# A change to a kernel

A Trainium2 kernel in raw Bass. Each change is traced through the code before it is run; then its result is given, and at the end why.

## The inputs

From the reference program:

~~~python
D_MODEL = 1024
BATCH = 1
SEQ = 1024
DEPTH = 1
DEC_BATCH = 8
DEC_SEQ = 16
PAST_LEN = 128
CHUNK = 64
W_A = 512
CONV_A_WIDTH = 3
N_HEADS = 4
HEAD_K = 128
HEAD_V = 128
W_QK = N_HEADS * HEAD_K
W_VV = N_HEADS * HEAD_V
W_QKV = 2 * W_QK + W_VV
CONV_QKV_WIDTH = 4
D_FF = 4 * D_MODEL
IN_SIZES = (W_A, W_A, W_A, W_QKV, W_VV, N_HEADS, N_HEADS, D_MODEL, D_MODEL)
IN_WIDTH = 3 * W_A + W_QKV + W_VV + 2 * N_HEADS + 2 * D_MODEL
EPS = 1e-6
kernel_name = "hybrid_stream_gconv_gdn_step"
_drawn_inputs = setup_inputs
def setup_inputs(seed: int = 0) -> dict:
    key = jax.random.key(seed)
    ks = jax.random.split(key, 24)
    f32 = jnp.float32
    nrm = lambda k, s, sc: jax.random.normal(k, s, f32) * sc
    dt = jnp.exp(jax.random.uniform(ks[10], (DEPTH, N_HEADS), f32, np.log(1e-3), np.log(1e-1)))
    return {
        "x_prompt": nrm(ks[0], (BATCH, SEQ, D_MODEL), 1.0),
        "x_sample": nrm(ks[1], (DEC_BATCH, DEC_SEQ, D_MODEL), 1.0),
        "state_conv_a": nrm(ks[2], (DEPTH, DEC_BATCH, CONV_A_WIDTH - 1, W_A), 1.0),
        "state_conv_qkv": nrm(ks[3], (DEPTH, DEC_BATCH, CONV_QKV_WIDTH - 1, W_QKV), 1.0),
        "state_delta": nrm(ks[4], (DEPTH, DEC_BATCH, N_HEADS, HEAD_K, HEAD_V), HEAD_K ** -0.5),
        "norm1_g": 1.0 + nrm(ks[5], (DEPTH, D_MODEL), 0.02),
        "w_in": nrm(ks[6], (DEPTH, D_MODEL, IN_WIDTH), D_MODEL ** -0.5),
        "conv_a_w": nrm(ks[7], (DEPTH, CONV_A_WIDTH, W_A), CONV_A_WIDTH ** -0.5),
        "w_a_out": nrm(ks[8], (DEPTH, W_A, D_MODEL), W_A ** -0.5),
        "conv_qkv_w": nrm(ks[9], (DEPTH, CONV_QKV_WIDTH, W_QKV), CONV_QKV_WIDTH ** -0.5),
        "a_log": jnp.log(jax.random.uniform(ks[11], (DEPTH, N_HEADS), f32, 1.0, 16.0)),
        "dt_bias": dt + jnp.log(-jnp.expm1(-dt)),
        "onorm_g": 1.0 + nrm(ks[12], (DEPTH, HEAD_V), 0.02),
        "w_b_out": nrm(ks[13], (DEPTH, W_VV, D_MODEL), W_VV ** -0.5),
        "w_o": nrm(ks[14], (DEPTH, D_MODEL, D_MODEL), D_MODEL ** -0.5),
        "norm2_g": 1.0 + nrm(ks[15], (DEPTH, D_MODEL), 0.02),
        "w_up": nrm(ks[16], (DEPTH, D_MODEL, D_FF), D_MODEL ** -0.5),
        "w_down": nrm(ks[17], (DEPTH, D_FF, D_MODEL), D_FF ** -0.5),
        "final_g": 1.0 + nrm(ks[18], (D_MODEL,), 0.02),
    }
def setup_inputs(seed=0):
    import zlib
    import numpy as np
    out = dict(_drawn_inputs(seed))
    spreads = {}
    factors = {'onorm_g': 8.0, 'norm2_g': 3.423, 'final_g': 2.896}
    for name, (base, spread) in spreads.items():
        noise = np.random.default_rng([zlib.crc32(name.encode()), seed]).standard_normal(out[name].shape)
        drawn = base * np.exp(spread * noise) if base else spread * noise
        out[name] = __import__('jax').numpy.asarray(drawn.astype(out[name].dtype))
    for name, factor in factors.items():
        out[name] = (out[name] * factor).astype(out[name].dtype)
    return out
~~~

## The kernel

This version passes the check below. Parts that the changes do not touch are left out, as marked.

~~~python
from contextlib import ExitStack
import numpy as np
import concourse.bass as bass
from concourse import mybir
ACT = mybir.ActivationFunctionType
ALU = mybir.AluOpType
F32 = mybir.dt.float32
F32R = mybir.dt.float32r
P = 128
D = 1024
KD = D // P
ROWS_P, STREAMS, SLEN = 1024, 8, 16
ROWS = ROWS_P + STREAMS * SLEN
RT = ROWS // P
# ... lines 15 to 18 left out
H = 4
WQKV = 1536
TQ = WQKV // P
# ... lines 22 to 27 left out
EPS = 1e-6
LEVELS = 7
LEVELS_S = 4
NEG = -1.0e30
C_ID, C_ONE, C_INC, C_NEG, C_STR, C_BLK, C_LEV = 0, 128, 256, 512, 768, 1024, 1152
C_SEQ = C_LEV + LEVELS * P
C_SEL = C_SEQ + STREAMS
C_END = C_SEL + 2 * H
# ... lines 36 to 42 left out
    same = (i // SLEN) == (j // SLEN)
    for n, block in enumerate((np.ones((P, P), bool), same)):
# ... lines 45 to 69 left out
def build(nc, x_prompt, x_sample, state_conv_a, state_conv_qkv, state_delta, norm1_g, w_in, conv_a_w,
          w_a_out, conv_qkv_w, a_log, dt_bias, onorm_g, w_b_out, w_o, norm2_g, w_up, w_down, final_g,
          table, y_prompt, y_sample, p_conv_a, p_conv_qkv, p_delta, s_conv_a, s_conv_qkv, s_delta):
    mem = Memory(nc)
    n_names = [0]
    def at(name, shape, dt, offset):
        n_names[0] += 1
        return nc.alloc_sbuf_tensor_at(f"{name}_{n_names[0]}", shape, dt, offset=offset)
    with ExitStack() as stack:
        ps = stack.enter_context(nc.psum_tensor("ps", [P, 8, 512], F32))
# ... lines 80 to 85 left out
        con = keep("con", C_END)
        vec = keep("vec", V_END)
        ba = keep("ba", RT, 2 * H)
        stat = keep("stat", 4, RT)
        half = keep("half", 80)
        hist_q = keep("hist_q", TQ, STREAMS * 3)
        hist_a = keep("hist_a", TA, STREAMS * 2)
        xn_hi = at("xn_hi", [P, KD, ROWS], F32R, mem.xn)
        xn_lo = at("xn_lo", [P, KD, ROWS], F32R, mem.xn + KD * ROWS * 4)
        rows = at("rows", [P, RT, D], F32, mem.h)
        qkv = at("qkv", [P, 3 * H, ROWS], F32, mem.q)
        ident = con[:, C_ID:C_ID + P]
        ones = con[:, C_ONE:C_ONE + P]
# ... lines 99 to 108 stand in the diff
        b.branch_a(w_in)
        b.states_out(3, TA, p_conv_a, s_conv_a)
        b.merge("a", w_in, w_a_out)
        b.recycle()
        b.close(w_o, x_prompt, x_sample, norm2_g, w_up, w_down, final_g, y_prompt, y_sample)
class Builder:
    def __init__(self, nc, stack, ps, at, mem, con, vec, ba, stat, half, hist_q, hist_a, xn_hi, xn_lo,
                 rows, qkv, ident, ones):
        self.nc, self.stack, self.ps, self.at, self.mem = nc, stack, ps, at, mem
        self.con, self.vec, self.ba, self.stat, self.half = con, vec, ba, stat, half
        self.hist_q, self.hist_a, self.xn_hi, self.xn_lo = hist_q, hist_a, xn_hi, xn_lo
        self.rows, self.qkv, self.ident, self.ones = rows, qkv, ident, ones
        self.n_sems, self.live = 0, []
    def sems(self, *names):
        self.n_sems += 1
        made = [self.nc.alloc_semaphore(name=f"{n}_{self.n_sems}") for n in names]
        self.live += made
        return made
    def recycle(self):
        self.nc.clear_and_free_semaphores(self.live)
        self.live = []
        self.nc.all_engine_barrier()
    def three(self, s):
        return self.ps[:, 3 * s:3 * s + 3, 0:NW]
    def product(self, out_set, k_tiles, w_hi, w_lo, x_hi, x_lo):
        nc = self.nc
        for g in range(NT):
            rows = slice(g * NW, (g + 1) * NW)
            for k in range(k_tiles):
                for n, (w, x) in enumerate(((w_hi, x_hi), (w_hi, x_lo), (w_lo, x_hi))):
                    last = nc.tensor.matmul(self.ps[:, 3 * out_set + g, 0:NW], w(k), x[:, k, rows],
# ... lines 140 to 146 stand in the diff
        t, q, h = self.mem.t, self.mem.q, self.mem.h
        raw, hi, lo = self.ring(2, t, t + 8192)
        tile_at = lambda f: q + f * ROWS * 4
# ... lines 150 to 152 left out
        gain = self.at("gain1", [P, D], F32, tile_at(8))
        scaled = [self.at("scaled0", [P, D], F32, tile_at(8) + 4096), self.at("scaled1", [P, D], F32, tile_at(8) + 8192)]
        junk = self.at("junk", [P, D], F32, tile_at(8) + 12288)
        w8 = self.at("w8", [P, KD, 2 * H], F32, tile_at(6))
        w8_hi = self.at("w8_hi", [P, KD, 2 * H], F32R, tile_at(6) + 256)
        w8_pad = self.at("w8_pad", [P, KD, P], F32R, tile_at(7))
        ba_rows = self.at("ba_rows", [4 * H, ROWS], F32, tile_at(5))
        vrow = self.at("vrow", [V_END, P], F32, tile_at(2))
# ... lines 161 to 168 stand in the diff
        v_turned, v_moved, w8_cleared, w8_split, ba_done, ba_moved, ba_turned, ba_out = self.sems(
            "v_turned", "v_moved", "w8_cleared", "w8_split", "ba_done", "ba_moved", "ba_turned", "ba_out")
        hi_done, lo_done, unit_done, pre_done, cleared, conv, tanh_done, out_done = self.sems(
            "hi_done", "lo_done", "unit_done", "pre_done", "cleared", "conv", "tanh_done", "out_done")
# ... lines 173 to 188 left out
        with nc.Block() as block:
            @block.sync
            def _(sp):
# ... lines 192 to 203 left out
                sp.dma_start(gain[:, :], norm1_g.to_broadcast([P, D])).then_inc(gain_in, 16)
                sp.dma_start(self.con[:, 0:C_INC], table[:, 0:C_INC]).then_inc(ident_in, 16)
# ... lines 206 to 212 left out
                for col, src in ((V_G1, norm1_g.rearrange("l (f p) -> (l f) p", p=P)),
# ... lines 214 to 216 left out
                                 (V_ON, onorm_g)):
                    sp.dma_start(vrow[col:col + src.shape[0], :], src).then_inc(loaded, 16)
                sp.dma_start(qrow[:, :], state_conv_qkv.rearrange("l s t c -> (l s t) c")).then_inc(loaded, 16)
                sp.dma_start(arow[:, :], state_conv_a.rearrange("l s t c -> (l s t) c")).then_inc(loaded, 16)
# ... lines 221 to 226 stand in the diff
                    act.wait_ge(x_in[group_of[r]], 16)
                    if r:
                        act.wait_ge(squared, r)
                    nc.scalar.activation(junk[:, :], self.rows[:, r, :], ACT.Square,
                                         accum_out=stat[:, 0, r:r + 1]).then_inc(squared, 1)
# ... lines 232 to 256 left out
                def squash(tile):
                    act.wait_ge(conv, STEPS * tile + 5)
# ... lines 259 to 264 stand in the diff
                rounded(0)
                square(2)
                split(1)
                rounded(1)
                square(3)
# ... lines 270 to 294 left out
                nc.scalar.copy(ba_rows[:, 2 * NW:ROWS], ps[0:4 * H, 6, 0:NW]).then_inc(ba_moved, 1)
                squash(0)
                squash(1)
                for tile in range(2, TQ):
                    if tile + 1 < TQ:
                        split(tile + 1)
# ... lines 301 to 306 stand in the diff
                nc.gpsimd.memset(pre[1][:, 0:3], 0.0).then_inc(cleared, 1)
                nc.gpsimd.memset(w8_pad[:, :, :].bitcast(F32), 0.0).then_inc(w8_cleared, 1)
                pool.wait_ge(half_set, 2)
                for r in range(RT):
# ... lines 311 to 316 stand in the diff
                    dve.wait_ge(squared, r + 1)
                    nc.vector.tensor_scalar(stat[:, 1, r:r + 1], stat[:, 0, r:r + 1], 1.0 / D, EPS,
                                            ALU.mult, ALU.add).then_inc(mean, 1)
                def scale(r):
# ... lines 321 to 325 left out
                    nc.vector.scalar_tensor_tensor(scaled[r % 2][:, :], self.rows[:, r, :], stat[:, 2, r:r + 1],
                                                   gain[:, :], ALU.mult, ALU.mult).then_inc(scaled_ok, 1)
                def left(r):
                    for x in range(2):
                        dve.wait_ge(n_hi, 2 * r + x + 1)
                        at = (slice(None), slice(4 * x, 4 * x + 4), slice(r * P, (r + 1) * P))
                        nc.vector.tensor_tensor(self.xn_lo[at], ps[:, t_bank(r) + x, :].rearrange("p (k c) -> p k c", c=P),
                                                self.xn_hi[at].bitcast(F32), ALU.subtract).then_inc(n_lo, 1)
# ... lines 334 to 336 left out
                def convolve(tile, between):
# ... lines 338 to 343 left out
                    if tile:
                        dve.wait_ge(out_done, 2 * tile)
# ... lines 346 to 350 left out
                    tail = self.tail[:, tile, :]
# ... lines 352 to 358 left out
                    nc.vector.scalar_tensor_tensor(out[:, 0:ROWS_P], th[:, 0:ROWS_P], 1.0,
                                                   acc[:, 0:ROWS_P], ALU.add, ALU.mult).then_inc(out_done, 1)
                    nc.vector.scalar_tensor_tensor(
                        out[:, ROWS_P:ROWS].rearrange("p (s t) -> p s t", t=SLEN),
                        streams(th)[:, :, 0:SLEN], 1.0, streams(acc)[:, :, 0:SLEN],
                        ALU.add, ALU.mult).then_inc(out_done, 1)
                nc.vector.memset(self.half[:, 0:44], -0.5).then_inc(half_set, 1)
                nc.vector.memset(self.half[:, 44:80], 0.5).then_inc(half_set, 1)
# ... lines 367 to 384 left out
                nc.vector.tensor_tensor(w8_pad[:, :, 2 * H:4 * H], w8[:, :, :], w8_hi[:, :, :].bitcast(F32),
                                        ALU.subtract).then_inc(w8_split, 1)
                dve.wait_ge(v_moved, 2)
                rest(2)
                convolve(0, None)
                convolve(1, 3)
# ... lines 391 to 398 stand in the diff
                    pe.wait_ge(scaled_ok, r + 1)
                    if r >= 2:
                        pe.wait_ge(n_lo, 2 * r - 2)
                    for k in range(KD):
                        last = nc.tensor.transpose(ps[:, t_bank(r) + k // 4, k % 4 * P:(k % 4 + 1) * P],
                                                   scaled[r % 2][:, k * P:(k + 1) * P], self.ident)
                    last.then_inc(turned, 1)
                def unit(tile, g, ks=range(KD)):
# ... lines 407 to 414 left out
                    for k in ks:
                        x_at, w = slice(g * NW, (g + 1) * NW), slice(k * P, (k + 1) * P)
                        for m, (y, x) in enumerate(((hi, self.xn_hi), (hi, self.xn_lo), (lo, self.xn_hi))):
                            last = nc.tensor.matmul(ps[:, bank(tile, g), 0:NW], y[:, s, w], x[:, k, x_at],
# ... lines 419 to 424 stand in the diff
                r = 3
                for g in range(2):
                    for tile in range(2):
                        unit(tile, g, range(4))
                        if r < RT:
                            turn(r)
# ... lines 431 to 435 left out
                pe.wait_ge(loaded, 16 * 8)
# ... lines 437 to 455 left out
                for tile in range(2, TQ):
                    for g in range(NT):
                        unit(tile, g)
                    if tile == 2:
                        pe.wait_ge(ba_moved, 2)
                        for r in range(RT):
# ... lines 462 to 467 stand in the diff
        lo = self.at("w_lo", [P, slots, 1024], F32R, split_at + slots * 4096)
        return raw, hi, lo
    def round_hi(self, raw, hi, slot, hi_done):
        self.nc.scalar.copy(hi[:, slot, :], raw[:, slot, :]).then_inc(hi_done, 1)
    def take_lo(self, raw, hi, lo, slot, lo_done):
        self.nc.vector.tensor_tensor(lo[:, slot, :], raw[:, slot, :], hi[:, slot, :].bitcast(F32),
                                     ALU.subtract).then_inc(lo_done, 1)
    def states_out(self, width, tiles, prompt_out, sample_out):
        nc, ps = self.nc, self.ps
        n = width - 1
        m = n * (1 + STREAMS)
        back = self.at("state_rows", [m, tiles * P], F32, self.mem.t)
        turned, copied, stored = self.sems("turned", "copied", "stored")
        per = 4
        with nc.Block() as block:
            @block.tensor
            def _(pe):
                for f in range(tiles):
                    last = nc.tensor.transpose(ps[0:m, f // per, f % per * P:(f % per + 1) * P],
                                               self.tail[:, f, 0:m], self.ident)
                last.then_inc(turned, 1)
            @block.vector
            def _(dve):
                dve.wait_ge(turned, 1)
                nc.vector.tensor_copy(back[:, :].rearrange("p (b c) -> p b c", c=per * P),
                                      ps[0:m, 0:tiles // per, 0:per * P]).then_inc(copied, 1)
            @block.sync
            def _(sp):
                sp.wait_ge(copied, 1)
# ... lines 497 to 615 stand in the diff
        signals = ("ngc", "sg", "gb", "kk", "pq", "ktr", "vtr", "dif", "dec", "egb", "kks", "fm", "ft", "pt", "kt", "vp",
# ... lines 617 to 622 stand in the diff
        part = lambda which, n: qkv[:, which * H:(which + 1) * H, n * P:(n + 1) * P]
        kind = lambda n: int(n == SAMPLE)
        last_level = lambda n: (LEVELS_S if n == SAMPLE else LEVELS) - 1
        idb = con[:, None, C_ID:C_ID + P].to_broadcast([P, H, P])
        per_row = lambda name, n: v[name][:, n, :, None].to_broadcast([P, H, P])
        table = lambda col, n: con[:, None, col + kind(n) * P:col + (kind(n) + 1) * P].to_broadcast([P, H, P])
# ... lines 629 to 635 left out
        def of(n):
            return lanes[n % 2], sem[n % 2], n // 2, 4 * (n % 2)
# ... lines 638 to 643 stand in the diff
                sp.dma_start(p_delta[0, 0].rearrange("h k v -> k h v"), state[:, :, :]).then_inc(stored, 16)
                for h in range(H):
                    sp.wait_ge(s_out, 2 * h + 2)
                    sp.dma_start(s_delta[0, :, h].rearrange("s k v -> k s v"), s_all[:, h, :, :]).then_inc(stored, 16)
                sp.wait_ge(stored, 16 * (H + 1))
            @block.gpsimd
            def _(pool):
                mul = lambda out, x, y: nc.gpsimd.tensor_tensor(out, x, y, ALU.mult)
                def tables(n):
                    b, s, c, _ = of(n)
# ... lines 654 to 659 left out
                    mul(b["ft"][:, :, :], table(C_STR, n), per_row("sigma", n)).then_inc(s["sg"], 1)
                def decayed(n):
                    b, s, c, _ = of(n)
# ... lines 663 to 670 left out
                def rooted(n):
                    b, s, c, _ = of(n)
                    pool.wait_ge(s["osq"], c + 1)
# ... lines 674 to 698 left out
            def _(act):
# ... lines 700 to 717 left out
                def squares(n):
                    b, s, c, z = of(n)
                    act.wait_ge(s["o"], c + 1)
                    if n:
                        act.wait_ge(sem[(n - 1) % 2]["sq"], H * ((n - 1) // 2 + 1))
                    for h in range(H):
                        nc.scalar.activation(junk[:, h, :], bank(z + 1)[:, h, :], ACT.Square,
                                             accum_out=v["osum"][:, n, h:h + 1]).then_inc(s["sq"], 1)
# ... lines 726 to 758 left out
            def _(dve):
# ... lines 760 to 818 left out
                def mean(n):
                    b, s, c, z = of(n)
                    dve.wait_ge(s["sq"], H * (c + 1))
                    nc.vector.scalar_tensor_tensor(v["osq"][:, n, :], v["osum"][:, n, :], 1.0 / P, v["q_eps"][:, n, :],
                                                   ALU.mult, ALU.add).then_inc(s["osq"], 1)
# ... lines 824 to 826 left out
                    tensor(b["on"][:, :, :], bank(z + 1), per_row("f", n), ALU.mult).then_inc(s["on"], 1)
                def spread(h):
                    ww = lanes[SAMPLE % 2]["ww"]
                    tensor(qkv[:, H + h, 0:STREAMS * P].rearrange("p (s c) -> p s c", c=P),
                           ww[:, h, None, :].to_broadcast([P, STREAMS, P]),
                           con[:, C_SEQ:C_SEL, None].to_broadcast([P, STREAMS, P]), ALU.mult).then_inc(wx_done, 1)
# ... lines 833 to 845 left out
                for period in PERIODS:
# ... lines 847 to 852 left out
                        factors(B)
                    if valid(A):
# ... lines 855 to 860 stand in the diff
                    if valid(A):
                        masked(A, 6)
# ... lines 863 to 892 left out
            def _(pe):
                mm, turn = nc.tensor.matmul, nc.tensor.transpose
# ... lines 895 to 964 left out
                def state_rows(n):
# ... lines 966 to 1023 left out
                for period in PERIODS:
# ... lines 1025 to 1029 left out
                    if valid(B):
                        key_products(B)
                    if valid(A):
# ... lines 1033 to 1038 stand in the diff
                        level_begin(A, 5)
                    if valid(B):
                        level_zero(B)
# ... lines 1042 to 1076 left out
    def gate_o(self, w_in):
        nc, ps = self.nc, self.ps
# ... lines 1079 to 1089 left out
        with nc.Block() as block:
            @block.sync
            def _(sp):
                for u in range(H):
                    if u >= 2:
                        sp.wait_ge(lo_done, u - 1)
                    sp.dma_start(raw[:, u % 2, :].rearrange("p (k c) -> p k c", c=P),
                                 cols[:, :, COL_Z + u * P:COL_Z + (u + 1) * P]).then_inc(raw_ready[u % 2], 16)
            @block.scalar
            def _(act):
                for u in range(H + 1):
                    if u < H:
                        act.wait_ge(raw_ready[u % 2], 16 * (u // 2) + 16)
                        if u >= 2:
                            act.wait_ge(projected, u - 1)
                        self.round_hi(raw, hi, u % 2, hi_done)
                    if u:
                        f = u - 1
                        act.wait_ge(projected, f + 1)
                        if f:
                            act.wait_ge(silu, f)
                        nc.scalar.activation(wide(th[:, :]), self.three(f % 2), ACT.Tanh, scale=0.5).then_inc(tanh_done, 1)
                        act.wait_ge(z_free, f + 1)
                        nc.scalar.activation(self.y_hi[:, f, :], gated[:, :], ACT.Copy, scale=0.5).then_inc(y_hi_done, 1)
            @block.vector
            def _(dve):
# ... lines 1116 to 1134 left out
            def _(pe):
                for u in range(H):
                    pe.wait_ge(lo_done, u + 1)
                    if u >= 2:
                        pe.wait_ge(silu, u - 1)
                    self.product(u % 2, KD, lambda k: hi[:, u % 2, k * P:(k + 1) * P],
                                 lambda k: lo[:, u % 2, k * P:(k + 1) * P], self.xn_hi, self.xn_lo
                                 ).then_inc(projected, 1)
    def merge(self, branch, w_in, w_out):
        nc, ps = self.nc, self.ps
# ... lines 1145 to 1151 left out
        prod = self.at("gated_y", [P, ROWS], F32, self.mem.t + 24576)
# ... lines 1153 to 1164 left out
        with nc.Block() as block:
            @block.sync
            def _(sp):
                def loads(i):
                    for s in (0, 2, 1):
                        if later(i):
                            sp.wait_ge(lo_done[s], i)
                        if s < 2:
                            dst = raw[:, s, :].rearrange("p (k c) -> p k c", c=P)
                            src = cols[:, :, bass.ds(i * (2 * P) + (col + s * P), P)]
                        else:
                            dst = raw[:, s, :].rearrange("p (k c) -> p k c", c=2 * P)
                            src = outs[:, :, bass.ds(i * (2 * P), 2 * P)]
                        sp.dma_start(dst, src).then_inc(raw_ready[s], 16)
                for i in range(N):
                    loads(i)
            @block.scalar
            def _(act):
# ... lines 1183 to 1206 left out
            def _(dve):
# ... lines 1208 to 1235 left out
            def _(pe):
# ... lines 1237 to 1253 left out
    def branch_a(self, w_in):
        nc, ps = self.nc, self.ps
# ... lines 1256 to 1263 left out
        self.tail = self.at("tail_a", [P, TA, 18], F32, self.mem.v + 2 * 4736 + 4608)
# ... lines 1265 to 1284 left out
        with nc.Block() as block:
            @block.sync
            def _(sp):
                for u in range(U):
                    if u >= 2:
                        sp.wait_ge(lo_done, u - 1)
                    c = COLS[u % 3] + u // 3 * P
                    sp.dma_start(raw[:, u % 2, :].rearrange("p (k c) -> p k c", c=P),
                                 cols[:, :, c:c + P]).then_inc(raw_ready[u % 2], 16)
            @block.scalar
            def _(act):
# ... lines 1296 to 1313 left out
            def _(dve):
# ... lines 1315 to 1349 left out
            def _(pe):
                for u in range(U):
                    pe.wait_ge(lo_done, u + 1)
                    if u >= 2:
                        f, kind = (u - 2) // 3, (u - 2) % 3
                        pe.wait_ge((c_out, u_in, out)[kind], (f + 1, 3 * f + 3, 3 * f + 3)[kind])
                    self.product(u % 2, KD, lambda k: hi[:, u % 2, k * P:(k + 1) * P],
                                 lambda k: lo[:, u % 2, k * P:(k + 1) * P], self.xn_hi, self.xn_lo
                                 ).then_inc(projected, 1)
    def close(self, w_o, x_prompt, x_sample, norm2_g, w_up, w_down, final_g, y_prompt, y_sample):
        nc, ps, stat = self.nc, self.ps, self.stat
# ... lines 1361 to 1377 left out
        junk = self.at("junk", [P, D], F32, raw_at + 12288)
        assert raw_at + 4 * 4096 + ROWS * 4 <= self.mem.h, (raw_at + 4 * 4096 + ROWS * 4, self.mem.h)
        x_first, x_in = self.sems("x_first", "x_in")
        gain_in, mix_hi, mix_lo, wo_done, added, squared, mean, rooted, scaled_ok = self.sems(
# ... lines 1382 to 1384 left out
        hi_done, lo_done, up_done, relu_done, relu_sq, a_hi_done, a_lo_done, down_done, summed = self.sems(
# ... lines 1386 to 1389 left out
        up = w_up[0].rearrange("(k p) c -> p k c", p=P)
# ... lines 1391 to 1500 left out
            def _(pool):
                for r in range(RT):
                    pool.wait_ge(mean, r + 1)
                    nc.gpsimd.tensor_tensor(stat[:, 2, r:r + 1], stat[:, 1, r:r + 1], self.half[:, 0:1],
                                            ALU.pow).then_inc(rooted, 1)
                for r in range(RT):
                    pool.wait_ge(f_mean, r + 1)
                    nc.gpsimd.tensor_tensor(stat[:, 2, r:r + 1], stat[:, 1, r:r + 1], self.half[:, 0:1],
                                            ALU.pow).then_inc(f_rooted, 1)
# ... lines 1510 to 1611 left out
                def turn(r):
                    pe.wait_ge(scaled_ok, r + 1)
                    if r >= 2:
                        pe.wait_ge(n_lo, 2 * r - 2)
                    for k in range(KD):
                        last = nc.tensor.transpose(ps[:, t_bank(r) + k // 4, k % 4 * P:(k % 4 + 1) * P],
                                                   scaled[:, k * P:(k + 1) * P], self.ident)
                    last.then_inc(turned, 1)
# ... lines 1620 to 1722 left out
~~~

## The check

Each version is built for the chip and then run in the instruction-level simulator with its race detector on. The run must end, and the outputs must be finite and agree with the reference within bounds. A version can fail by a data race, a semaphore race, a deadlock, NaN or inf, wrong values, a read of memory that it has not written, or a refusal by the build. The simulator fills memory that was never written with NaN and refuses most reads of bytes that still belong to an earlier tile.

## Change 1, to the kernel above

~~~diff
--- before.py
+++ after.py
@@ -99,10 +99,8 @@
         b = Builder(nc, stack, ps, at, mem, con, vec, ba, stat, half, hist_q, hist_a, xn_hi, xn_lo,
                     rows, qkv, ident, ones)
         b.front(table, norm1_g, norm2_g, conv_qkv_w, conv_a_w, onorm_g, state_conv_qkv, state_conv_a,
-                x_prompt, x_sample, w_in)
-        b.states_out(4, TQ, p_conv_qkv, s_conv_qkv)
-        b.recycle()
-        b.delta(a_log, dt_bias, state_delta, p_delta, s_delta)
+                x_prompt, x_sample, w_in, a_log, dt_bias)
+        b.delta(state_delta, p_delta, s_delta, p_conv_qkv, s_conv_qkv)
         b.recycle()
         b.gate_o(w_in)
         b.merge("b", w_in, w_b_out)
@@ -140,7 +138,7 @@
                                             start=(k == 0 and n == 0), stop=(k == k_tiles - 1 and n == 2))
         return last
     def front(self, table, norm1_g, norm2_g, conv_qkv_w, conv_a_w, onorm_g, state_conv_qkv, state_conv_a,
-              x_prompt, x_sample, w_in):
+              x_prompt, x_sample, w_in, a_log, dt_bias):
         nc, ps, stat = self.nc, self.ps, self.stat
         L, S0 = padded(4)
         A = L - 3
@@ -161,8 +159,12 @@
         qrow = self.at("qrow", [STREAMS * 3, WQKV], F32, tile_at(2) + 512)
         arow = self.at("arow", [STREAMS * 2, WA], F32, tile_at(2) + 512 + 6144)
         self.tail = self.at("tail_q", [P, TQ, 27], F32, h + 20000)
+        square_of = [self.at(f"square{n}", [P, ROWS], F32, h + 9472 + n * ROWS * 4) for n in range(2)]
+        v, alog, dtb, ea, gseq, egls = self.gate_tables()
         x_in = self.sems(*(f"x_in{n}" for n in range(5)))
         raw_ready = self.sems("raw_ready0", "raw_ready1")
+        gates_in, k_squared, summed, gate_act, gate_dve, gate_pe, root_done = self.sems(
+            "gates_in", "k_squared", "summed", "gate_act", "gate_dve", "gate_pe", "root_done")
         ident_in, gain_in, loaded, w8_in, half_set = self.sems("ident_in", "gain_in", "loaded", "w8_in", "half_set")
         squared, mean, rooted, scaled_ok, turned, n_hi, n_lo = self.sems(
             "squared", "mean", "rooted", "scaled_ok", "turned", "n_hi", "n_lo")
@@ -221,6 +223,10 @@
                 sp.dma_start(self.con[:, C_INC:C_END], table[:, C_INC:C_END]).then_inc(loaded, 16)
                 for tile in range(2, TQ):
                     load(tile)
+                    if tile == 3:
+                        sp.wait_ge(scaled_ok, RT)
+                        sp.dma_start(alog[:, :], a_log.to_broadcast([P, H])).then_inc(gates_in, 16)
+                        sp.dma_start(dtb[:, :], dt_bias.to_broadcast([P, H])).then_inc(gates_in, 16)
             @block.scalar
             def _(act):
                 def square(r):
@@ -259,6 +265,11 @@
                     if tile:
                         act.wait_ge(out_done, 2 * tile)
                     nc.scalar.activation(th[:, 0:A], acc[:, 0:A], ACT.Tanh, scale=0.5).then_inc(tanh_done, 1)
+                def squares(f):
+                    act.wait_ge(out_done, 2 * f + 2)
+                    if f >= 2:
+                        act.wait_ge(summed, f - 1)
+                    nc.scalar.activation(square_of[f % 2][:, :], self.qkv[:, f, :], ACT.Square).then_inc(k_squared, 1)
                 square(0)
                 square(1)
                 split(0)
@@ -301,6 +312,25 @@
                     for g in range(NT):
                         evacuate(tile, g)
                     squash(tile)
+                    if tile == 2:
+                        squares(0)
+                    if tile <= 2 * H:
+                        squares(tile - 1)
+                    if tile == 3:
+                        act.wait_ge(gates_in, 32)
+                        nc.scalar.activation(ea[:, :], alog[:, :], ACT.Exp).then_inc(gate_act, 1)
+                        act.wait_ge(ba_out, 1)
+                        nc.scalar.activation(v["tb"][:, :, :], self.ba[:, :, 0:H], ACT.Tanh, scale=0.5).then_inc(gate_act, 1)
+                        act.wait_ge(gate_dve, 3)
+                        nc.scalar.activation(v["y"][:, :, :], v["ax"][:, :, :], ACT.Exp, scale=-1.0).then_inc(gate_act, 1)
+                    if tile == 9:
+                        act.wait_ge(gate_dve, 22)
+                        nc.scalar.activation(v["eg"][:, :, :], v["gc"][:, :, :], ACT.Exp).then_inc(gate_act, 1)
+                        nc.scalar.activation(v["ekt"][:, :, :], v["glc"][:, :, :], ACT.Exp).then_inc(gate_act, 1)
+                        nc.scalar.activation(v["egl"][:, :, :], ps[:, 6, 64:64 + RT * H].rearrange("p (r c) -> p r c", c=H),
+                                             ACT.Exp).then_inc(gate_act, 1)
+                        nc.scalar.activation(egls[:, :, :], ps[:, 6, 128:128 + STREAMS * H].rearrange("p (r c) -> p r c", c=H),
+                                             ACT.Exp).then_inc(gate_act, 1)
             @block.gpsimd
             def _(pool):
                 nc.gpsimd.memset(pre[0][:, 0:3], 0.0).then_inc(cleared, 1)
@@ -311,6 +341,10 @@
                     pool.wait_ge(mean, r + 1)
                     nc.gpsimd.tensor_tensor(stat[:, 2, r:r + 1], stat[:, 1, r:r + 1], self.half[:, 0:1],
                                             ALU.pow).then_inc(rooted, 1)
+                pool.wait_ge(gate_dve, 24)
+                nc.gpsimd.tensor_tensor(v["root"][:, :, :], v["k_eps"][:, :, :],
+                                        self.half[:, 44:80].rearrange("p (r c) -> p r c", c=H),
+                                        ALU.pow).then_inc(root_done, 1)
             @block.vector
             def _(dve):
                 def mean_of(r):
@@ -391,8 +425,52 @@
                 dve.wait_ge(ba_turned, 1)
                 nc.vector.tensor_copy(self.ba[:, :, :],
                                       ps[:, 4, 0:RT * 2 * H].rearrange("p (r c) -> p r c", c=2 * H)).then_inc(ba_out, 1)
+                vv, tt_, ts_, stt = nc.vector, nc.vector.tensor_tensor, nc.vector.tensor_scalar, nc.vector.scalar_tensor_tensor
+                al = {k: a[:, :, :] for k, a in v.items()}
+                n = [0]
+                def step(ins):
+                    n[0] += 1
+                    ins.then_inc(gate_dve, 1)
+                    dve.wait_ge(gate_dve, n[0])
                 for tile in range(2, TQ):
                     convolve(tile, tile + 2 if tile + 2 < TQ else None)
+                    if tile == 2:
+                        dve.wait_ge(gates_in, 32)
+                        dve.wait_ge(ba_out, 1)
+                        step(tt_(al["xa"], self.ba[:, :, H:2 * H], dtb[:, None, :].to_broadcast([P, RT, H]), ALU.add))
+                        step(ts_(al["sp"], al["xa"], -1.0, None, ALU.mult))
+                        step(tt_(al["ax"], al["xa"], al["sp"], ALU.max))
+                    if tile == 4:
+                        dve.wait_ge(gate_act, 3)
+                        step(ts_(al["den"], al["y"], 2.0, None, ALU.add))
+                        step(vv.reciprocal(al["rec"], al["den"]))
+                        step(tt_(al["sr"], al["y"], al["rec"], ALU.mult))
+                        step(tt_(al["s2"], al["sr"], al["sr"], ALU.mult))
+                        step(ts_(al["poly"], al["s2"], 1.0 / 17, None, ALU.mult))
+                        for k in (15, 13, 11, 9, 7, 5, 3):
+                            step(stt(al["poly"], al["poly"], 1.0 / k, al["s2"], ALU.add, ALU.mult))
+                        step(stt(al["sp"], al["poly"], 1.0, al["sr"], ALU.add, ALU.mult))
+                        step(ts_(al["xa"], al["xa"], 0.0, -0.5, ALU.max, ALU.mult))
+                        step(tt_(al["sp"], al["xa"], al["sp"], ALU.subtract))
+                        step(stt(al["g"], al["sp"], 2.0, ea[:, None, :].to_broadcast([P, RT, H]), ALU.mult, ALU.mult))
+                        assert n[0] == 19, n
+                        step(tt_(gseq[:, :, :], self.con[:, C_SEQ:C_SEL, None].to_broadcast([P, STREAMS, H]),
+                                 v["g"][:, RT - 1, None, :].to_broadcast([P, STREAMS, H]), ALU.mult))
+                    if tile == 8:
+                        dve.wait_ge(gate_pe, 1)
+                        step(vv.tensor_copy(al["gc"], ps[:, 6, 0:RT * H].rearrange("p (r c) -> p r c", c=H)))
+                        step(tt_(al["glc"], ps[:, 6, 64:64 + RT * H].rearrange("p (r c) -> p r c", c=H), al["gc"],
+                                 ALU.subtract))
+                        step(ts_(al["beta"], al["tb"], 0.5, 0.5, ALU.mult, ALU.add))
+                    if tile == 10:
+                        dve.wait_ge(summed, 2 * H)
+                        sums = ps[:, 5, 0:2 * H * RT].rearrange("p (h r) -> p r h", r=RT)
+                        step(ts_(al["k_eps"], sums[:, :, H:2 * H], 4 * EPS, None, ALU.add))
+                        step(ts_(al["q_eps"], sums[:, :, 0:H], 4 * EPS, P * EPS, ALU.add, ALU.mult))
+                        step(vv.reciprocal(al["rk2"], al["k_eps"]))
+                        step(tt_(al["sigma"], al["beta"], al["rk2"], ALU.mult))
+                dve.wait_ge(root_done, 1)
+                step(ts_(al["vr"], al["root"], 0.5, None, ALU.mult))
             @block.tensor
             def _(pe):
                 def turn(r):
@@ -419,6 +497,12 @@
                                                     start=(k == 0 and m == 0), stop=(k == KD - 1 and m == 2))
                     if ks[-1] == KD - 1:
                         last.then_inc(unit_done, 1)
+                def sums(f):
+                    pe.wait_ge(k_squared, f + 1)
+                    for r in range(RT):
+                        last = nc.tensor.matmul(ps[:, 5, f * RT + r:f * RT + r + 1], square_of[f % 2][:, r * P:(r + 1) * P],
+                                                self.con[:, C_ONE:C_ONE + 1], start=True, stop=True)
+                    last.then_inc(summed, 1)
                 pe.wait_ge(ident_in, 16)
                 for r in range(3):
                     turn(r)
@@ -462,6 +546,34 @@
                             last = nc.tensor.matmul(ps[:, 4, r * 2 * H:(r + 1) * 2 * H], ba_rows[:, r * P:(r + 1) * P],
                                                     self.con[0:4 * H, C_SEL:C_SEL + 2 * H], start=True, stop=True)
                         last.then_inc(ba_turned, 1)
+                    if 3 <= tile < 3 + 2 * H:
+                        sums(tile - 3)
+                    if tile == 7:
+                        pe.wait_ge(gate_dve, 20)
+                        mm, con = nc.tensor.matmul, self.con
+                        gp = v["g"][:, 0:RT - 1, :].rearrange("p r c -> p (r c)")
+                        gs = v["g"][:, RT - 1, :]
+                        a, b = H * (RT - 1), H * RT
+                        mm(ps[:, 6, 0:a], con[:, C_INC:C_INC + P], gp, start=True, stop=True)
+                        mm(ps[:, 6, a:b], con[:, C_INC + P:C_INC + 2 * P], gs, start=True, stop=True)
+                        mm(ps[:, 6, 64:64 + a], self.ones, gp, start=True, stop=True)
+                        mm(ps[:, 6, 64 + a:64 + b], con[:, C_BLK:C_BLK + P], gs, start=True, stop=True)
+                        mm(ps[:, 6, 128:128 + STREAMS * H], self.ones, gseq[:, :, :].rearrange("p s c -> p (s c)"),
+                           start=True, stop=True).then_inc(gate_pe, 1)
+    def gate_tables(self):
+        at = [self.mem.h + RT * D * 4 - 4544]
+        def small(name, *free):
+            a = self.at(name, [P, *free], F32, at[0])
+            at[0] += -(-int(np.prod(free)) * 4 // 32) * 32
+            return a
+        names = ("tb", "beta", "xa", "ax", "y", "den", "rec", "sr", "s2", "poly", "sp", "g", "gc", "eg", "glc", "ekt",
+                 "egl", "k_eps", "rk2", "sigma", "root", "vr", "q_eps", "osq", "f", "osum")
+        v = {n: small(n, RT, H) for n in names}
+        alog, dtb, ea = small("alog", H), small("dtb", H), small("ea", H)
+        gseq, egls = small("gseq", STREAMS, H), small("egls", STREAMS, H)
+        assert at[0] <= self.mem.h + RT * D * 4, at[0] - self.mem.h
+        self.gates, self.egls = v, egls
+        return v, alog, dtb, ea, gseq, egls
     def ring(self, slots, raw_at, split_at):
         raw = self.at("w_raw", [P, slots, 1024], F32, raw_at)
         hi = self.at("w_hi", [P, slots, 1024], F32R, split_at)
@@ -497,119 +609,25 @@
                 sp.dma_start(prompt_out.rearrange("l b t c -> (l b t) c"), back[0:n, :]).then_inc(stored, 16)
                 sp.dma_start(sample_out.rearrange("l s t c -> (l s t) c"), back[n:m, :]).then_inc(stored, 16)
                 sp.wait_ge(stored, 32)
-    def delta(self, a_log, dt_bias, state_delta, p_delta, s_delta):
-        nc, ps, con, ba = self.nc, self.ps, self.con, self.ba
+    def delta(self, state_delta, p_delta, s_delta, conv_prompt, conv_sample):
         at, t = self.at, [self.mem.t]
         def small(name, *free):
             a = at(name, [P, *free], F32, t[0])
             t[0] += -(-int(np.prod(free)) * 4 // 32) * 32
             return a
-        names = ("tb", "beta", "xa", "ax", "y", "den", "rec", "sr", "s2", "poly", "sp", "g", "gc", "eg", "glc", "ekt",
-                 "egl", "k_eps", "rk2", "sigma", "root", "vr", "q_eps", "osq", "f", "osum")
-        v = {n: small(n, RT, H) for n in names}
-        alog, dtb, ea = small("alog", H), small("dtb", H), small("ea", H)
-        gseq, egls = small("gseq", STREAMS, H), small("egls", STREAMS, H)
-        s_all = small("s_all", H, STREAMS, P)
-        state, sd, junk = small("state", H, P), small("sd", H, P), small("junk", H, P)
-        square = [at(f"square{n}", [P, ROWS], F32, t[0] + n * ROWS * 4) for n in range(2)]
         lanes = []
         for n in range(2):
             b = {k: small(f"{k}{n}", H, P) for k in ("dec", "ft", "egb", "kt", "vp", "pt", "qg", "kg", "ti", "tt")}
             b["yy"], b["ww"], b["on"] = b["egb"], b["ti"], b["vp"]
             lanes.append(b)
-        assert t[0] <= self.mem.h + RT * D * 4, (t[0] - self.mem.h)
-        (loaded, squared, summed, act_done, dve_done, pool_done, pe_done) = self.sems(
-            "loaded", "squared", "summed", "act_done", "dve_done", "pool_done", "pe_done")
-        with nc.Block() as block:
-            @block.sync
-            def _(sp):
-                sp.dma_start(alog[:, :], a_log.to_broadcast([P, H])).then_inc(loaded, 16)
-                sp.dma_start(dtb[:, :], dt_bias.to_broadcast([P, H])).then_inc(loaded, 16)
-            @block.scalar
-            def _(act):
-                for f in range(2 * H):
-                    if f >= 2:
-                        act.wait_ge(summed, f - 1)
-                    nc.scalar.activation(square[f % 2][:, :], self.qkv[:, f, :], ACT.Square).then_inc(squared, 1)
-                nc.scalar.activation(v["tb"][:, :, :], ba[:, :, 0:H], ACT.Tanh, scale=0.5).then_inc(act_done, 1)
-                act.wait_ge(loaded, 32)
-                nc.scalar.activation(ea[:, :], alog[:, :], ACT.Exp).then_inc(act_done, 1)
-                act.wait_ge(dve_done, 3)
-                nc.scalar.activation(v["y"][:, :, :], v["ax"][:, :, :], ACT.Exp, scale=-1.0).then_inc(act_done, 1)
-                act.wait_ge(pe_done, 1)
-                act.wait_ge(dve_done, 22)
-                nc.scalar.activation(v["eg"][:, :, :], v["gc"][:, :, :], ACT.Exp).then_inc(act_done, 1)
-                nc.scalar.activation(v["ekt"][:, :, :], v["glc"][:, :, :], ACT.Exp).then_inc(act_done, 1)
-                nc.scalar.activation(v["egl"][:, :, :], ps[:, 2, 0:RT * H].rearrange("p (r c) -> p r c", c=H),
-                                     ACT.Exp).then_inc(act_done, 1)
-                nc.scalar.activation(egls[:, :, :], ps[:, 3, 0:STREAMS * H].rearrange("p (r c) -> p r c", c=H),
-                                     ACT.Exp).then_inc(act_done, 1)
-            @block.gpsimd
-            def _(pool):
-                pool.wait_ge(dve_done, 24)
-                nc.gpsimd.tensor_tensor(v["root"][:, :, :], v["k_eps"][:, :, :],
-                                        self.half[:, 44:80].rearrange("p (r c) -> p r c", c=H),
-                                        ALU.pow).then_inc(pool_done, 1)
-            @block.vector
-            def _(dve):
-                n = [0]
-                def step(ins):
-                    n[0] += 1
-                    ins.then_inc(dve_done, 1)
-                    dve.wait_ge(dve_done, n[0])
-                vv, tt_, ts_, stt = nc.vector, nc.vector.tensor_tensor, nc.vector.tensor_scalar, nc.vector.scalar_tensor_tensor
-                al = {k: a[:, :, :] for k, a in v.items()}
-                dve.wait_ge(loaded, 32)
-                step(tt_(al["xa"], ba[:, :, H:2 * H], dtb[:, None, :].to_broadcast([P, RT, H]), ALU.add))
-                step(ts_(al["sp"], al["xa"], -1.0, None, ALU.mult))
-                step(tt_(al["ax"], al["xa"], al["sp"], ALU.max))
-                dve.wait_ge(act_done, 3)
-                step(ts_(al["den"], al["y"], 2.0, None, ALU.add))
-                step(vv.reciprocal(al["rec"], al["den"]))
-                step(tt_(al["sr"], al["y"], al["rec"], ALU.mult))
-                step(tt_(al["s2"], al["sr"], al["sr"], ALU.mult))
-                step(ts_(al["poly"], al["s2"], 1.0 / 17, None, ALU.mult))
-                for k in (15, 13, 11, 9, 7, 5, 3):
-                    step(stt(al["poly"], al["poly"], 1.0 / k, al["s2"], ALU.add, ALU.mult))
-                step(stt(al["sp"], al["poly"], 1.0, al["sr"], ALU.add, ALU.mult))
-                step(ts_(al["xa"], al["xa"], 0.0, -0.5, ALU.max, ALU.mult))
-                step(tt_(al["sp"], al["xa"], al["sp"], ALU.subtract))
-                step(stt(al["g"], al["sp"], 2.0, ea[:, None, :].to_broadcast([P, RT, H]), ALU.mult, ALU.mult))
-                assert n[0] == 19, n
-                step(tt_(gseq[:, :, :], con[:, C_SEQ:C_SEL, None].to_broadcast([P, STREAMS, H]),
-                         v["g"][:, RT - 1, None, :].to_broadcast([P, STREAMS, H]), ALU.mult))
-                dve.wait_ge(pe_done, 1)
-                step(vv.tensor_copy(al["gc"], ps[:, 1, 0:RT * H].rearrange("p (r c) -> p r c", c=H)))
-                step(tt_(al["glc"], ps[:, 2, 0:RT * H].rearrange("p (r c) -> p r c", c=H), al["gc"], ALU.subtract))
-                dve.wait_ge(act_done, 1)
-                step(ts_(al["beta"], al["tb"], 0.5, 0.5, ALU.mult, ALU.add))
-                dve.wait_ge(summed, 2 * H)
-                sums = ps[:, 0, 0:2 * H * RT].rearrange("p (h r) -> p r h", r=RT)
-                step(ts_(al["k_eps"], sums[:, :, H:2 * H], 4 * EPS, None, ALU.add))
-                step(ts_(al["q_eps"], sums[:, :, 0:H], 4 * EPS, P * EPS, ALU.add, ALU.mult))
-                step(vv.reciprocal(al["rk2"], al["k_eps"]))
-                step(tt_(al["sigma"], al["beta"], al["rk2"], ALU.mult))
-                dve.wait_ge(pool_done, 1)
-                step(ts_(al["vr"], al["root"], 0.5, None, ALU.mult))
-            @block.tensor
-            def _(pe):
-                for f in range(2 * H):
-                    pe.wait_ge(squared, f + 1)
-                    for r in range(RT):
-                        last = nc.tensor.matmul(ps[:, 0, f * RT + r:f * RT + r + 1], square[f % 2][:, r * P:(r + 1) * P],
-                                                con[:, C_ONE:C_ONE + 1], start=True, stop=True)
-                    last.then_inc(summed, 1)
-                pe.wait_ge(dve_done, 20)
-                gp = v["g"][:, 0:RT - 1, :].rearrange("p r c -> p (r c)")
-                gs = v["g"][:, RT - 1, :]
-                nc.tensor.matmul(ps[:, 1, 0:H * (RT - 1)], con[:, C_INC:C_INC + P], gp, start=True, stop=True)
-                nc.tensor.matmul(ps[:, 1, H * (RT - 1):H * RT], con[:, C_INC + P:C_INC + 2 * P], gs, start=True, stop=True)
-                nc.tensor.matmul(ps[:, 2, 0:H * (RT - 1)], self.ones, gp, start=True, stop=True)
-                nc.tensor.matmul(ps[:, 2, H * (RT - 1):H * RT], con[:, C_BLK:C_BLK + P], gs, start=True, stop=True)
-                nc.tensor.matmul(ps[:, 3, 0:STREAMS * H], self.ones, gseq[:, :, :].rearrange("p s c -> p (s c)"),
-                                 start=True, stop=True).then_inc(pe_done, 1)
-        self.delta_lanes(v, egls, s_all, state, sd, junk, lanes, state_delta, p_delta, s_delta)
-    def delta_lanes(self, v, egls, s_all, state, sd, junk, lanes, state_delta, p_delta, s_delta):
+        s_all = at("s_all", [P, H, STREAMS, P], F32, t[0])
+        t[0] = self.mem.h + 22016
+        state, sd, junk = small("state", H, P), small("sd", H, P), small("junk", H, P)
+        assert t[0] <= self.mem.h + RT * D * 4 - 4544
+        self.delta_lanes(self.gates, self.egls, s_all, state, sd, junk, lanes, state_delta, p_delta, s_delta,
+                         conv_prompt, conv_sample)
+    def delta_lanes(self, v, egls, s_all, state, sd, junk, lanes, state_delta, p_delta, s_delta,
+                    conv_prompt, conv_sample):
         nc, ps, con, qkv = self.nc, self.ps, self.con, self.qkv
         SAMPLE = RT - 1
         gain = self.vec[:, V_ON:V_ON + 1]
@@ -617,6 +635,9 @@
                    "kg", "qg", "x", "yy", "t0", "tr", "tt", "p", "ti", "fin", "tl", "ks", "rr", "u", "ww", "o", "s",
                    "sq", "osq", "f", "on", "otr", "oout")
         sem = [dict(zip(signals, self.sems(*(f"{s}{n}_done" for s in signals)))) for n in range(2)]
+        tails_turned, tails_out, tails_stored = self.sems("tails_turned", "tails_out", "tails_stored")
+        M_TAIL = 3 * (1 + STREAMS)
+        tails = self.at("state_rows", [M_TAIL, WQKV], F32, self.mem.t + 2 * 10 * 2048)
         state_done, sd_done, s_in, zeroed, wx_done, s_halves, s_decay_d, s_decay_p, s_out, stored = self.sems(
             "state_done", "sd_done", "s_in", "zeroed", "wx_done", "s_halves", "s_decay_d", "s_decay_p", "s_out", "stored")
         bank = lambda n: ps[:, n, :].rearrange("p (h c) -> p h c", c=P)
@@ -638,6 +659,10 @@
         with nc.Block() as block:
             @block.sync
             def _(sp):
+                sp.wait_ge(tails_out, 1)
+                sp.dma_start(conv_prompt.rearrange("l b t c -> (l b t) c"), tails[0:3, :]).then_inc(tails_stored, 16)
+                sp.dma_start(conv_sample.rearrange("l s t c -> (l s t) c"), tails[3:M_TAIL, :]).then_inc(tails_stored, 16)
+                sp.wait_ge(tails_stored, 32)
                 for h in range(H):
                     sp.dma_start(s_all[:, h, :, :], state_delta[0, :, h].rearrange("s k v -> k s v")).then_inc(s_in, 16)
                 sp.wait_ge(state_done, RT - 1)
@@ -855,6 +880,10 @@
                         masked(A, 5)
                     if valid(B):
                         first(B)
+                        if B == 0:
+                            dve.wait_ge(tails_turned, 1)
+                            nc.vector.tensor_copy(tails[:, :].rearrange("p (b c) -> p b c", c=512),
+                                                  ps[0:M_TAIL, 4:7, :]).then_inc(tails_out, 1)
                         keys(B)
                         masked(B, 1)
                         values(B)
@@ -1033,6 +1062,12 @@
                         level_end(A, 4)
                     if valid(B):
                         query_products(B)
+                    if B == 0:
+                        for f in range(TQ):
+                            last = turn(ps[0:M_TAIL, 4 + f // 4, f % 4 * P:(f % 4 + 1) * P], self.tail[:, f, :], self.ident)
+                        last.then_inc(tails_turned, 1)
+                    if B == 1:
+                        pe.wait_ge(tails_out, 1)
                     if valid(old):
                         turn_output(old)
                     if valid(A):
~~~

### Trace

1. Hunks in order.
 - build: `states_out` for qkv and one `recycle` go. `front` gains `a_log, dt_bias`; `delta` gains the conv outputs.
 - front names: `square_of` at h+9472, `gate_tables()`, seven semaphores.
 - sync: two small DMAs after `load(3)`, on `gates_in`.
 - scalar: `squares(f)`, gate activations at tiles 3 and 9. gpsimd: the `root` power.
 - vector: 28 counted `step`s at tiles 2, 4, 8, 10 and the end. tensor: `sums` into bank 5, gate products into bank 6.
 - delta: tables and squares removed, `s_all` and `state` moved.
 - delta_lanes: twelve transposes into banks 4 to 6, a copy to `tails`, two stores.

2. Gate table space. Each of 26 names is 36*4 = 144, rounded to 160: 4160. Three of 32 give 96, two of 128 give 256. The total is 4512, against 4544. The tables occupy h+32320 to h+36832, over rows 7 and 8 of the input.

3. Are those rows dead at the first write? `alog` and `dtb` are loaded after `sp.wait_ge(scaled_ok, RT)`, so the DVE has read all nine rows, and `squared` preceded each scale. `ea` and `xa` follow `gates_in` 32. `tb` follows `gates_in` on ACT as well, so rows 7 and 8 are finished.

4. `square_of`: 2*4608 from h+9472 ends at h+18688, below `self.tail` at h+20000. It covers rows 2 to 4. The first write waits `out_done` 2, from convolve(0), after the scaling. Could `acc`, `th` or `pre` lie there? Their lines are left out. `pre` is cleared by the pool with no wait, so it cannot lie over rows being loaded. Two buffers of 4736 are exactly 9472, which fits `acc` and `th` at h. This is inference, not a printed line.

5. The `squares` and `sums` ring. ACT at tile 2 does squares(0) and squares(1), needing `out_done` 2 and 4. At tile 3, squares(2) waits `summed` 1, from PE tile 3, whose sums(0) needs `k_squared` 1: met at ACT tile 2. At tile 5, squares(4) waits `summed` 3, from PE tile 5, sums(2), needing `k_squared` 3, ACT tile 3. The last is squares(7) at tile 8, `summed` 6, from PE tile 8. PE ends with sums(7) at tile 10. Slots f%2 are reused only after sums(f-2).

6. Does squares(t-1) block convolve(t-1)? That convolve may stop for the low half of tile t+1, whose `split(t + 1)` heads ACT iteration t. The split precedes the new wait, and `squash(t)` already waits `out_done` 2t, the same value. No cycle there.

7. Gate chain counts. Tile 2 gives steps 1 to 3. Tile 4: den 4, rec 5, sr 6, s2 7, poly 8, seven more to 15, sp 16, xa 17, sp 18, g 19, gseq 20. Tile 8: 21 to 23. Tile 10: k_eps 24 to sigma 27. The final `vr` is 28. The waits 3, 20, 22 and 24 match their producers.

8. Is there a cycle through those waits? DVE tile 2 needs `gates_in`, whose DMA needs only load(3) and scaling, both before convolve(2). ACT tile 3 waits `gate_dve` 3: DVE did those before convolve(3), which squash(3) already required. DVE tile 4 waits `gate_act` 3, issued at the end of ACT tile 3. PE tile 7 waits 20 from DVE tile 4. DVE tile 8 waits `gate_pe`, set in PE tile 7. ACT tile 9 waits 22 from DVE tile 8. DVE tile 10 waits `summed` 8 from PE tile 10. Every wait points backward or to an independent engine position.

9. Other removed waits: `act_done` 1 for `beta` is covered by `gate_act` 3 at tile 4, which includes `tb` as the second increment. `ba` is read by DVE and ACT after `ba_out` 1. All `gate_act` increments come from ACT in order, `gate_dve` from DVE.

10. PSUM in front. Bank 6: the ba copy by ACT finished before `ba_moved`, and PE writes at tile 7. DVE reads it in steps 21 and 22; ACT reads only after 22, so the two readers do not meet. This respects the Trainium skill's PSUM page, on which readers from two engines in one bank and quadrant also collide. Bank 5: one PE writer, DVE reads after `summed` 8. Each product is a lone start/stop matmul, so a cleared bit loses nothing. Could `bank(tile, g)` return 5 or 6? It is left out. Units stand half-open across turns that use `t_bank` pairs, and ba results sit in 4 to 6, pointing to units outside 4 to 6. Not provable from the printed lines.

11. Delta layout. Lanes take 2*10*2048 = 40960 from t. `tails` starts there with 6144 bytes, inside `s_all` (16384, to t+57344). SP waits `tails_stored` 32 before the `s_in` loads, so the overlap is safe. `tail` at h+20000 is read by transposes before `tails_out`, before those loads. `state`, `sd`, `junk` are h+22016 to h+28160, below the gates. `s_all` clears `state` if h-t >= 35328. The named keepers are near 10.7 KB; with xn 73728, qkv 55296 and rows 36864 against 208 KiB, about 36 KB remains, which fits, though Memory is unseen.

12. Tail transposes. M_TAIL = 27 equals the tail width; f//4 gives banks 4, 5, 6. Lane 0 has z = 0, banks 0 to 3, so period B = 0 leaves 4 to 7 idle. Does key_products(1) overwrite them before the explicit `pe.wait_ge(tails_out, 1)`, which follows query_products(1)? DVE places the copy before keys(0), masked(0,1) and values(0). PE's remaining levels of chunk 0 in period 0 consume such later masked results, and VectorE is strict FIFO, so the copy is over before PE reaches period 1. The level waits are partly left out; this order is the riskiest point.

13. Could DVE's `tails_turned` wait deadlock? PE reaches the transposes after query_products(0). A wait there on keys(0), or on other work behind the copy, would close a cycle; its body is left out, and for the first chunk the lane's banks are fresh. SP's later `s_in` serves chunk 8, far behind.

14. Semaphores: with one recycle gone, front's roughly 50 and delta's 39*2+13 = 91 live together, below the 256 on the core, of which some are reserved. The barrier formerly between front and the next block was the block end, as with front to states_out.

15. Weighing: no printed line gives a race or a cycle. The riskiest new access is the DVE read of banks 4 to 6 against key_products(1), ordered by DVE queue position and PE's period-0 waits on later DVE work. Hidden bank maps leave some doubt; the forecast is a pass.

Verdict before the run: it passes the check (chance of passing: 71 in 100).

### Result

The version passed the check. It also gave the right result on a Trainium2 chip.

## Why change 1 passed

A near version failed with a data race:

~~~text
RaceCondition: Single-core race (core 0)
WRITE(alog_59_107) without proper synchronization with prior op WRITE(rows_10_58) that updates x_in4_1 to 16, but this WRITE only waited on x_in4_1 >= 0. Both are SDMA packets (numbered per (queue, engine) ring, over the whole run, in the order their producers registered them): prior is packets on HWDGE queue of SP (qSPDynamicHW) engines 0,1,2,3,4,5,6,7,8,9,10,11,12,13,14,15 (#8 on engine 0); current is packets on HWDGE queue of SP (qSPDynamicHW) engines 0,1,2,3,4,5,6,7,8,9,10,11,12,13,14,15 (#18 on engine 0): same ring (engine 0), but no packet from #8 up to (not including) #18 carries DMB or [cut]
[cut]
~~~

From that version to this one:

~~~diff
--- before.py
+++ after.py
@@ -222,8 +222,10 @@
                 sp.dma_start(arow[:, :], state_conv_a.rearrange("l s t c -> (l s t) c")).then_inc(loaded, 16)
                 sp.dma_start(self.con[:, C_INC:C_END], table[:, C_INC:C_END]).then_inc(loaded, 16)
-                sp.dma_start(alog[:, :], a_log.to_broadcast([P, H])).then_inc(gates_in, 16)
-                sp.dma_start(dtb[:, :], dt_bias.to_broadcast([P, H])).then_inc(gates_in, 16)
                 for tile in range(2, TQ):
                     load(tile)
+                    if tile == 3:
+                        sp.wait_ge(scaled_ok, RT)
+                        sp.dma_start(alog[:, :], a_log.to_broadcast([P, H])).then_inc(gates_in, 16)
+                        sp.dma_start(dtb[:, :], dt_bias.to_broadcast([P, H])).then_inc(gates_in, 16)
             @block.scalar
             def _(act):
@@ -311,8 +313,8 @@
                         evacuate(tile, g)
                     squash(tile)
-                    if 1 <= tile <= 2 * H:
-                        squares(tile - 1)
                     if tile == 2:
                         squares(0)
+                    if tile <= 2 * H:
+                        squares(tile - 1)
                     if tile == 3:
                         act.wait_ge(gates_in, 32)
~~~

The easiest place to break is the load of `alog` and `dtb`. The gate tables start at h + 36864 - 4544 = h+32320. After 26 entries of 160 bytes, `alog` sits at h+36480, inside row 8 of `rows` (h+32768 to h+36864), which the last input load fills. Three things must be over first: that load, ScalarE's read of the row in `square`, and the DVE's read of the row in the scaling.

`sp.wait_ge(scaled_ok, RT)` covers all three. `scaled_ok` reaches 9 only when all nine rows are scaled. Each scaling takes a statistic that follows `squared`, and each square waits `x_in[group_of[r]]` at 16.

The near version issued both small DMAs straight after the `self.con[:, C_INC:C_END]` load, with no wait. Its message names the pair: the write of `alog` against the earlier write of `rows` that raises `x_in4_1` to 16, where the later write "only waited on x_in4_1 >= 0". Both are on SP's HWDGE queue. The two versions also differ in the order of `squares(0)` and `squares(1)` at tile 2; the printed part of the message does not speak of that.

The rule comes from the message and from the Trainium skill's DMA page: two DMAs on one queue and engine that write the same bytes are not ordered by the queue; a wait on the earlier one's completion semaphore, made by the issuer or, as here, reaching it through other engines' semaphores, orders them. Without the wait, input data could also land over `alog`, or `alog` over an input value not yet scaled; that outcome was not run.

The trace in hindsight. The forecast was right. Step 3 decided it: it asks whether rows 7 and 8 are dead at the first write, and closes on `sp.wait_ge(scaled_ok, RT)`, the line the near version lacks. Recounted: 4160 + 96 + 256 = 4512 bytes of tables, step 28 for the final `vr`, 39 signals, the 35328 bound. 

Steps 4, 10, 11, 12 and 13 rested partly on left-out lines or a guess: the place of `acc` and `th`, the map `bank(tile, g)`, `Memory`, the level waits and the `query_products` body. Step 14's "roughly 50" was an estimate; 42 names are printed. The pass settles these doubts for the checker, and the chip run gave the right result. The step 15 choice of riskiest access, banks 4 to 6, was a different place from the one the near version's run exposed.

To carry over. When small DMA loads are moved earlier into space that overlays an input buffer, compute the byte range and find a wait covering both the earlier load's completion and the last read of those bytes. Sharing one HWDGE queue does not order the two writes.
